# A change to a kernel

A Trainium2 kernel in raw Bass. Each change is traced through the code before it is run; then its result is given, and at the end why.

## The inputs

From the reference program:

~~~python
D_MODEL = 1024
BATCH = 1
SEQ = 2048
DEPTH = 1
CHUNK = 64
Q_BLOCK = 128
MIX_WIDTH = D_MODEL
DIFF_WIDTH = MIX_WIDTH // 2
HGRN_WIDTH = MIX_WIDTH - DIFF_WIDTH
DIFF_HEAD_DIM = 64
DIFF_HEADS = DIFF_WIDTH // (2 * DIFF_HEAD_DIM)
HGRN_EXPAND = 128
HGRN_HEADS = HGRN_WIDTH // HGRN_EXPAND
HGRN_DK = HGRN_EXPAND
HGRN_DV = HGRN_WIDTH // HGRN_HEADS
D_FF = ((8 * D_MODEL + 3 * 256 - 1) // (3 * 256)) * 256
NORM_EPS = 1e-6
IN_WIDTHS = (
    2 * DIFF_HEADS * DIFF_HEAD_DIM,
    2 * DIFF_HEADS * DIFF_HEAD_DIM,
    DIFF_HEADS * 2 * DIFF_HEAD_DIM,
    HGRN_HEADS * HGRN_DK,
    HGRN_HEADS * HGRN_DK,
    HGRN_HEADS * HGRN_DV,
    HGRN_HEADS * HGRN_DV,
)
D_IN = sum(IN_WIDTHS)
SPLIT_POINTS = tuple(int(v) for v in np.cumsum(IN_WIDTHS)[:-1])
kernel_name = "hymba_diffattn_hgrn2_trunk"
_drawn_inputs = setup_inputs
def setup_inputs(seed: int = 0) -> dict:
    key = jax.random.key(seed)
    ks = jax.random.split(key, 17)
    def normal(k, shape, scale):
        return jax.random.normal(k, shape, jnp.float32) * scale
    return {
        "x": normal(ks[0], (BATCH, SEQ, D_MODEL), 1.0),
        "attn_norm_g": 1.0 + normal(ks[1], (DEPTH, D_MODEL), 0.02),
        "w_in": normal(ks[2], (DEPTH, D_MODEL, D_IN), D_MODEL ** -0.5),
        "q_norm_g": 1.0 + normal(ks[3], (DEPTH, DIFF_HEAD_DIM), 0.02),
        "k_norm_g": 1.0 + normal(ks[4], (DEPTH, DIFF_HEAD_DIM), 0.02),
        "lambda_q1": normal(ks[5], (DEPTH, DIFF_HEAD_DIM), 0.1),
        "lambda_k1": normal(ks[6], (DEPTH, DIFF_HEAD_DIM), 0.1),
        "lambda_q2": normal(ks[7], (DEPTH, DIFF_HEAD_DIM), 0.1),
        "lambda_k2": normal(ks[8], (DEPTH, DIFF_HEAD_DIM), 0.1),
        "subln_g": 1.0 + normal(ks[9], (DEPTH, 2 * DIFF_HEAD_DIM), 0.02),
        "lower_bounds": normal(ks[10], (DEPTH, HGRN_HEADS * HGRN_DK), 0.1),
        "hgrn_norm_g": 1.0 + normal(ks[11], (DEPTH, HGRN_DV), 0.02),
        "w_out": normal(ks[12], (DEPTH, MIX_WIDTH, D_MODEL), MIX_WIDTH ** -0.5),
        "ffn_norm_g": 1.0 + normal(ks[13], (DEPTH, D_MODEL), 0.02),
        "w_gate": normal(ks[14], (DEPTH, D_MODEL, D_FF), D_MODEL ** -0.5),
        "w_up": normal(ks[15], (DEPTH, D_MODEL, D_FF), D_MODEL ** -0.5),
        "w_down": normal(ks[16], (DEPTH, D_FF, D_MODEL), D_FF ** -0.5),
    }
def setup_inputs(seed=0):
    import zlib
    import numpy as np
    out = dict(_drawn_inputs(seed))
    spreads = {}
    factors = {'q_norm_g': 4.432,
     'k_norm_g': 5.52,
     'lambda_q1': 8.0,
     'lambda_k2': 2.952,
     'subln_g': 4.934,
     'hgrn_norm_g': 6.869,
     'ffn_norm_g': 4.325}
    for name, (base, spread) in spreads.items():
        noise = np.random.default_rng([zlib.crc32(name.encode()), seed]).standard_normal(out[name].shape)
        drawn = base * np.exp(spread * noise) if base else spread * noise
        out[name] = __import__('jax').numpy.asarray(drawn.astype(out[name].dtype))
    for name, factor in factors.items():
        out[name] = (out[name] * factor).astype(out[name].dtype)
    return out
~~~

## The kernel

This version passes the check below. Parts that the changes do not touch are left out, as marked.

~~~python
import math
from contextlib import ExitStack
import concourse.bass as bass
from concourse import mybir
P = 128
D = 1024
SEQ = 2048
DH = 64
HEADS = 4
W = 512
D_FF = 2816
EPS = 1e-6
# ... lines 13 to 21 left out
KS = D // P
# ... lines 23 to 40 left out
class Alloc:
    used = 0
    def __init__(self, nc, ctx, prefix):
        self.nc, self.ctx, self.prefix = nc, ctx, prefix
    def place(self, name, shape, dt):
        size = -(-math.prod(shape[1:]) * (1 if dt == mybir.dt.uint8 else 4) // 32) * 32
        Alloc.used += size
        self.ctx.callback(Alloc.free, size)
        return self.ctx.enter_context(self.nc.sbuf_tensor(f"{self.prefix}_{name}", shape, dt))
    @staticmethod
    def free(size):
        Alloc.used -= size
    def sb(self, name, shape, dt=F32):
        gap = -Alloc.used % LINE
        if gap and math.prod(shape[1:]) * 4 >= LINE:
            self.place(f"{name}_gap", [P, gap // 4], F32)
        return self.place(name, shape, dt)
    def bank(self, name):
        return self.ctx.enter_context(self.nc.psum_tensor(f"{self.prefix}_{name}", [P, 512], F32))
    def sem(self, name):
        return self.ctx.enter_context(self.nc.semaphore(f"{self.prefix}_{name}"))
def make_constants(nc, ident, pair_sel, ones, eps):
    with ExitStack() as ctx:
        a = Alloc(nc, ctx, "const")
# ... lines 65 to 110 left out
    for at, k, f in ((AT_A21, 0, 1), (AT_A22, 1, 1), (AT_A11, 0, 0), (AT_A12, 1, 0)):
# ... lines 112 to 122 left out
    for at, src in zip((FF_S1, FF_S3, FF_S2, FF_S4), (ahead.ff_sum[:, 0, :], ahead.results[:, 1, :], ahead.ff_sum[:, 1, :], ahead.ff_sum[:, 2, :])):
        dst = ff[at][:, half * (SEQ // P // 4):(half + 1) * (SEQ // P // 4), q // 2, :]
        sp.dma_start(dst, src.rearrange("p (t n) -> p t n", n=P)).then_inc(ahead.ff_sums_stored, 16)
def sum_ff(nc, pool, ahead, done):
    a12, a21, a22, a11 = (ahead.results[:, n, :] for n in range(4))
    s1, s2, s4 = (ahead.ff_sum[:, n, :] for n in range(3))
    nc.gpsimd.tensor_tensor(s1, a21, a22, ALU.add).then_inc(ahead.ff_summed, 1)
    pool.wait_ge(ahead.ff_summed, done + 1)
    nc.gpsimd.tensor_tensor(a21, a11, a21, ALU.subtract).then_inc(ahead.ff_summed, 1)
    nc.gpsimd.tensor_tensor(s2, s1, a11, ALU.subtract).then_inc(ahead.ff_summed, 1)
    pool.wait_ge(ahead.ff_summed, done + 3)
    nc.gpsimd.tensor_tensor(s4, a12, s2, ALU.subtract).then_inc(ahead.ff_summed, 1)
def load_operand(sp, source, dst, sem):
    sp.dma_start(dst[:].bitcast(F32), source).then_inc(sem, 16)
class First:
    def __init__(self, a, landed, shared, lent):
        self.k_in, self.q_in, self.rf_in, self.rqk_in, self.small_in, self.last_value_stored = landed
        self.shared, self.lent = shared, lent
        queries = lent[:, 1, :].rearrange("p (w m n) -> p w m n", w=2, m=2)
        self.q_hl, self.q_lh = queries[:, 0], queries[:, 1]
        self.v = lent[:, 0, :].bitcast(F32).rearrange("p (t n) -> p t n", n=P)
        self.k = a.sb("k", [P, 2, TB], F32R)
        self.rf = a.sb("rf", [P, HEADS, TB])
        self.lams = a.sb("lams", [P, 4, DH])
        self.g_col, self.rg_col = a.sb("g_col", [P, 1]), a.sb("rg_col", [P, 1])
        self.lam_dots = a.sb("lam_dots", [P, 2])
        self.mask_rows = a.sb("mask_rows", [P, P // 2], F32R)
        self.mask_keys = a.sb("mask_keys", [P, P // 2], F32R)
    def rows(self, t):
        return self.shared[:, t, :].rearrange("p (h n) -> p h n", n=TB)
class Ahead:
    PLACES = 4
    def __init__(self, a, sems, shared, lent):
        self.w_in, self.f_in = sems[:FS // 2], sems[FS // 2:FS // 2 + 2]
        self.w_hi_made, self.w_lo_made, self.f_hi_made, self.f_lo_made, self.ff_summed, self.ff_sums_stored = sems[FS // 2 + 2:-3]
        self.stored = sems[-3:]
        self.full = a.sb("full", [P, OPERANDS + 1, HALF_SLABS, P])
        self.results = a.sb("results", [P, 4, TB])
        self.ff_sum = a.sb("ff_sum", [P, 4, TB])
        last_full = self.full[:].rearrange("p (a b) s n -> p a (b s n)", a=2)
        self.w_raw = [t.rearrange("p (j n) -> p j n", j=2) for t in (shared[:, 0, :], shared[:, 1, :], last_full[:, 0], last_full[:, 1])]
        slabs = FS // 2
        operand = [lent[:, i, 0:slabs * P].rearrange("p (s n) -> p s n", n=P) for i in range(3)]
        self.f_raw, self.f_hi, self.f_lo = operand[0].bitcast(F32), operand[1], operand[2]
        self.w_hi, self.w_lo = (lent[:, i, slabs * P:slabs * P + 512] for i in (1, 2))
        self.parts = (slice(0, slabs // 2 + 1), slice(slabs // 2 + 1, slabs))
    @staticmethod
    def sems_needed():
        return FS // 2 + 2 + 6 + 3
    def quarter(self, k):
        j, side = divmod(k // self.PLACES, 2)
        return self.w_raw[k % self.PLACES][:, j, side * 512:(side + 1) * 512]
# ... lines 175 to 188 left out
def load_keys(sp, mid, h, tokens, dst, sem):
    for part, name in ((slice(0, DH), "qk_hi"), (slice(DH, P), "qk_lo")):
        sp.dma_start(dst[part].bitcast(F32), head_rows(mid[name], h, W, tokens)).then_inc(sem, 16)
def load_features(sp, scratch, b, dst, sem):
    sp.dma_start(dst, scratch[:, b * TB:(b + 1) * TB].rearrange("(h p) n -> p h n", p=P)).then_inc(sem, 16)
def project(nc, x, attn_g, w_in, q_g, k_g, ident, pair_sel, eps, out, masks, early, lambdas, subln_g, hgrn_g, w_out,
            out_operands):
    KH = KS // 2
# ... lines 197 to 199 left out
    TOTAL = BLOCKS * UNITS
    GROUPS = BLOCKS * len(ORDER)
    SQUARE_UNIT, SCALE_UNIT = 4, 6
    FIRST_PIECE = 8
    SLABS = {8: (0, 1, 2), 10: (3, 4, 5), 12: (6, 7)}
    w_view = w_in.rearrange("(s p) n -> p s n", p=P)
    def kind(gi):
        return ORDER[gi % len(ORDER)]
    QK_GROUPS = [gi for gi in range(GROUPS) if kind(gi) in (Q, K)]
    HANDED = [gi for gi in range(GROUPS) if kind(gi) in (HQ, HG)]
    with ExitStack() as ctx:
        a = Alloc(nc, ctx, "proj")
        x_tok = early.shared[:].rearrange("p a (b n) -> p (a b) n", n=D)
        junk = a.sb("junk", [P, D])
        x_sumsq = a.sb("x_sumsq", [P, SUB])
        x_rms = a.sb("x_rms", [P, SUB])
        x_rrms = a.sb("x_rrms", [P, SUB])
        g_col = a.sb("g_col", [P, KS])
        qk_g = a.sb("qk_g", [P, 2])
        qk_gs = a.sb("qk_gs", [P, 2])
        warm = a.sb("warm", [P, 1])
        h_hi = [early.lent[:, 0:2].rearrange("p a (s n) -> p (a s) n", n=TB), a.sb("h_hi1", [P, KS, TB], F32R)]
        h_lo = [a.sb(f"h_lo{b}", [P, KS, TB], F32R) for b in range(2)]
        w_raw = [a.sb(f"w_raw{b}", [P, KH, W]) for b in range(2)]
        w_hi = [a.sb(f"w_hi{b}", [P, KH, W], F32R) for b in range(2)]
        w_lo = [a.sb(f"w_lo{b}", [P, KH, W], F32R) for b in range(2)]
        qk_sq = [a.sb(f"qk_sq{b}", [P, W]) for b in range(2)]
        qk_sumsq = a.sb("qk_sumsq", [P, SUB, W // DH])
        qk_rms = a.sb("qk_rms", [P, SUB, W // DH])
        qk_rrms = a.sb("qk_rrms", [P, SUB, W // DH])
        qk_norm = a.sb("qk_norm", [P, SUB, W])
        stage = [[a.sb(f"stage{b}{k}", [P, SUB, TB]) for k in range(2)] for b in range(2)]
        mask_work = a.sb("mask_work", [P, masks.shape[2]])
        prod = [a.bank(f"prod{t}") for t in range(SUB)]
        turned = [a.bank(f"turned{b}") for b in range(2)]
        qk_turned = [a.bank(f"qk_turned{b}") for b in range(2)]
        first_banks = (prod, (*turned, *qk_turned))
        mask_step = a.sem("mask_step")
        mask_rows_made = a.sem("mask_rows_made")
        small_made = a.sem("small_made")
        piece_in = a.sem("piece_in")
        piece_made = a.sem("piece_made")
        piece_stored = a.sem("piece_stored")
        copied = a.sem("copied")
        gains_in = a.sem("gains_in")
        qk_gains_in = a.sem("qk_gains_in")
        gain_scaled = a.sem("gain_scaled")
        x_in = [a.sem(f"x_in{t}") for t in range(SUB)]
        w_in_sem = [a.sem(f"w_in{b}") for b in range(2)]
# ... lines 249 to 275 left out
        def destinations(gi):
            tok = slice(gi // len(ORDER) * TB, (gi // len(ORDER) + 1) * TB)
            def features(name, row=0):
                return out[name][row:row + W, tok].rearrange("(t p) n -> p t n", p=P)
            def tokens(name):
                return out[name][tok, :].rearrange("(t p) n -> p t n", p=P)
            return {Q: lambda: [features("qk_hi"), features("qk_lo")], K: lambda: [features("qk_hi", W), features("qk_lo", W)],
# ... lines 283 to 294 left out
        def _(sp):
            def load_x(nb, t):
                sp.dma_start(x_tok[:, t, :], x[nb * TB + t * P:nb * TB + (t + 1) * P, :]).then_inc(x_in[t], 16)
            def load_w(n):
                g, half = divmod(n % UNITS, 2)
                src = w_view[:, half * KH:(half + 1) * KH, ORDER[g] * W:(ORDER[g] + 1) * W]
                sp.dma_start(w_raw[n % 2][:], src).then_inc(w_in_sem[n % 2], 16)
# ... lines 302 to 394 left out
        def _(act):
            def split_w(n):
# ... lines 397 to 401 left out
                nc.scalar.activation(w_hi[n % 2][:], w_raw[n % 2][:], ACT.Copy).then_inc(w_hi_made, 1)
# ... lines 403 to 409 left out
            def root_x(nb, tiles):
                act.wait_ge(squares_made, nb * SUB + tiles.stop)
                nc.scalar.activation(x_rms[:, tiles], x_sumsq[:, tiles], ACT.Sqrt, bias=eps[:], scale=1.0 / D).then_inc(x_rms_made, 1)
            def first_h_high(half, s):
                act.wait_ge(first_turned, half * KS + s // 2 * 2 + 2)
                src = first_banks[half][s // 2][:, s % 2 * 2 * P:(s % 2 + 1) * 2 * P]
                nc.scalar.activation(h_hi[0][:, s, half * 2 * P:(half + 1) * 2 * P], src, ACT.Copy,
                                     scale=g_col[:, s:s + 1]).then_inc(first_hi_made, 1)
            def h_high(nb, s):
                act.wait_ge(slab_turned, (nb - 1) * KS + s + 1)
                nc.scalar.activation(h_hi[nb % 2][:, s, :], turned[s % 2][:], ACT.Copy, scale=g_col[:, s:s + 1]).then_inc(h_hi_made, 1)
            def norm_high(gi):
# ... lines 422 to 426 left out
                for t in range(SUB):
                    act.wait_ge(norm_turned, T + t + 1)
                    dst = stage[gi % 2][0][:, :, t * P:(t + 1) * P].bitcast(F32R)
                    nc.scalar.activation(dst, qk_turned[t % 2][:].rearrange("p (c n) -> p c n", n=P), ACT.Copy,
                                         scale=gain).then_inc(norm_hi_made, 1)
            def finish(gi):
                first, second = stage[gi % 2]
                if kind(gi) in (Q, K):
                    T = QK_GROUPS.index(gi) * SUB
                    for t in range(SUB):
# ... lines 437 to 441 left out
                        nc.scalar.activation(qk_rms[:, t, :], qk_sumsq[:, t, :], ACT.Sqrt, bias=eps[:], scale=1.0 / DH).then_inc(rms_made, 1)
# ... lines 443 to 445 left out
                for t in range(SUB):
# ... lines 447 to 449 left out
                    elif kind(gi) == HF:
                        nc.scalar.activation(first[:, t, :], prod[t][:], ACT.Sigmoid)
                        nc.scalar.activation(second[:, t, :], prod[t][:], ACT.Sigmoid, scale=-1.0).then_inc(tile_read, 1)
# ... lines 453 to 487 left out
        def _(dve):
            def split_w(n):
                dve.wait_ge(w_hi_made, n + 1)
                nc.vector.tensor_tensor(w_lo[n % 2][:], w_raw[n % 2][:], w_hi[n % 2][:].bitcast(F32), ALU.subtract).then_inc(w_lo_made, 1)
# ... lines 492 to 521 left out
            def finish(gi):
                first, second = stage[gi % 2]
                if kind(gi) in (Q, K):
                    T = QK_GROUPS.index(gi) * SUB
                    for t in range(SUB):
# ... lines 527 to 534 left out
                        nc.vector.tensor_tensor(qk_norm[:, t, :].rearrange("p (h n) -> p h n", n=DH),
                                                prod[t][:].rearrange("p (h n) -> p h n", n=DH),
                                                qk_rrms[:, t, :].unsqueeze(2).to_broadcast([P, W // DH, DH]),
# ... lines 538 to 552 left out
                first_h_low(1, s)
            dve.wait_ge(qk_gains_in, 64)
            nc.vector.tensor_scalar(qk_gs[:, 0:1], qk_g[:, 0:1], DH ** -0.5, None, ALU.mult).then_inc(gain_scaled, 1)
            nc.vector.tensor_copy(qk_gs[:, 1:2], qk_g[:, 1:2]).then_inc(gain_scaled, 1)
            for n in range(TOTAL):
                b, u = divmod(n, UNITS)
                gi = n // 2
                if n + 1 < TOTAL:
                    split_w(n + 1)
                if n == 2:
                    dve.wait_ge(gain_scaled, 2)
                if n % 2 == 0 and gi and kind(gi - 1) in (Q, K):
                    norm_low(gi - 1)
                if b + 1 < BLOCKS:
                    if u == SCALE_UNIT:
                        scale_x(rooted(b + 1), b + 1, slice(0, SUB))
                    for s in SLABS.get(u, ()):
                        h_low(b + 1, s)
                if n % 2:
                    finish(gi)
            nc.vector.memset(early.mask_rows[:].bitcast(F32), 0.0).then_inc(mask_rows_made, 1)
            nc.vector.memset(early.mask_keys[:].bitcast(F32), 0.0).then_inc(mask_rows_made, 1)
            dve.wait_ge(mask_rows_made, 2)
            nc.vector.memset(early.mask_rows[0:1].bitcast(F32), 1.0).then_inc(mask_rows_made, 1)
            nc.vector.memset(early.mask_keys[0:1].bitcast(F32), MASKED).then_inc(mask_rows_made, 1)
            dve.wait_ge(early.small_in, 16 * 6)
            for n in range(2):
                lams = early.lams
                nc.vector.tensor_tensor_reduce(out=lams[:, 2 * n, :], in0=lams[:, 2 * n, :], in1=lams[:, 2 * n + 1, :], scale=1.0,
                                               scalar=0.0, op0=ALU.mult, op1=ALU.add,
                                               accum_out=early.lam_dots[:, n:n + 1]).then_inc(small_made, 1)
            nc.vector.tensor_scalar(early.g_col[:], early.g_col[:], 1.0 - LAM_INIT, None, ALU.mult).then_inc(small_made, 1)
            dve.wait_ge(mask_rows_made, 4)
            dve.wait_ge(small_made, 3)
        @block.tensor
        def _(pe):
            def first_turn(half):
                for t in range(2 * half, 2 * half + 2):
                    pe.wait_ge(x_scaled, t + 1)
                    for s in range(KS):
                        at = s % 2 * 2 * P + t % 2 * P
                        last = pe.transpose(first_banks[half][s // 2][:, at:at + P], x_tok[:, t, s * P:(s + 1) * P], ident[:])
                        if t % 2:
                            last.then_inc(first_turned, 1)
            def turn_slab(nb, s):
                if s == 0:
                    pe.wait_ge(x_scaled, (nb + 1) * SUB)
# ... lines 600 to 604 left out
            def turn_norm(gi, t):
# ... lines 606 to 609 left out
                for c in range(W // P):
# ... lines 611 to 613 left out
            for n in range(TOTAL):
                b, u = divmod(n, UNITS)
                gi, half = n // 2, n % 2
                hi, lo, wh, wl = h_hi[b % 2], h_lo[b % 2], w_hi[half], w_lo[half]
# ... lines 618 to 620 left out
                for t in range(SUB):
# ... lines 622 to 629 left out
                    for k in range(KH):
                        s = half * KH + k
# ... lines 632 to 652 left out
def mix_tokens(nc, mid, ident, eps, mask, mix, early, out_operands, first_full, first_full_in, first_b, first_b_in, first_hi, last_stored):
# ... lines 654 to 668 left out
    RING = 4
# ... lines 670 to 686 left out
    runs, at = {}, 0
# ... lines 688 to 750 left out
    with ExitStack() as ctx:
        a = Alloc(nc, ctx, "att")
# ... lines 753 to 758 left out
        mask_rows, mask_keys, lam_dots = early.mask_rows, early.mask_keys, early.lam_dots
# ... lines 760 to 776 left out
        ring = ctx.enter_context(nc.psum_tensor("att_ring", [P, RING * 512], F32))
        turned = [a.bank(f"turned{b}") for b in range(2)]
        out_bank = a.bank("out")
        r = Alloc(nc, ctx, "rec")
        rq, rk, rf = early.rows(0), early.rows(1), early.rf
        rv, rgate = (r.sb(n, [P, CH, W]) for n in ("v", "gate"))
# ... lines 783 to 786 left out
        ro = r.sb("o", [P, CH, W])
        ro_sq = r.sb("o_sq", [P, W])
# ... lines 789 to 793 left out
        fill_banks = [fill_bank[:], ring[:, SPARE * 512:(SPARE + 1) * 512]]
# ... lines 795 to 860 left out
        def _(sp):
# ... lines 862 to 873 left out
            def store(h, c):
# ... lines 875 to 878 left out
                else:
                    dst = mix[W + (c - TURNS) * P:W + (c - TURNS + 1) * P, h * TB:(h + 1) * TB]
# ... lines 881 to 985 left out
        def _(act):
            def exponentiate(s, m):
                b = s % 2
                for n, (bank, key, width) in enumerate(runs[s, m]):
                    act.wait_ge(max_made, 2 * s + m + 1)
                    nc.scalar.activation(expo[b][:, m, key:key + width], ring[:, bank * 512:bank * 512 + width], ACT.Exp,
# ... lines 992 to 999 left out
            def take_chunk(h, c):
# ... lines 1001 to 1007 left out
                nc.scalar.activation(staged_at(h, c), turned[slot % 2][:], ACT.Copy, scale=col[:]).then_inc(slot_taken, 1)
                act.wait_ge(slot_taken, slot + 1)
                act.sem_inc(staged, 1)
            def read_output(s):
                h, j = divmod(s, STEPS)
                act.wait_ge(group_used, WEIGH[s, groups_of(s) - 1] + 1)
                nc.scalar.activation(o_all[h % 2][:, j, :], out_bank[:, 0:P], ACT.Copy, scale=inv[:, s % 2, 0:1]).then_inc(o_read, 1)
# ... lines 1015 to 1033 left out
            def take_row_roots(h, first, end):
                act.wait_ge(o_squared, h * STEPS + end)
                nc.scalar.activation(o_rms[:, first:end], o_sumsq[:, first:end], ACT.Sqrt, bias=eps[:], scale=1.0 / P).then_inc(o_rms_made, 1)
            def take_roots(h, rows):
                act.wait_ge(r_summed, (h + 1) * CH)
                nc.scalar.activation(ro_rms[:], ro_sumsq[:].rearrange("p c h -> p (c h)"), ACT.Sqrt, bias=eps[:], scale=1.0 / C).then_inc(r_rms_made, 1)
                take_row_roots(h, 0, rows)
            def normalise(h, c):
                if c < TURNS:
                    act.wait_ge(o_rrms_made, h + 1)
                    for t in range(c * GROUP, (c + 1) * GROUP):
                        nc.scalar.activation(o_all[h % 2][:, t, :], o_all[h % 2][:, t, :], ACT.Copy, scale=o_rrms[:, t:t + 1]).then_inc(o_normed, 1)
                else:
# ... lines 1047 to 1049 left out
                    for t in range(CH):
                        part = ro[:, t, head * C:(head + 1) * C]
                        at = t * HEADS + head
                        nc.scalar.activation(part, part, ACT.Copy, scale=ro_rrms[:, at:at + 1]).then_inc(r_scaled, 1)
# ... lines 1054 to 1088 left out
        def _(dve):
            def maximum(s, m):
                b = s % 2
                n_runs, final = len(runs[s, m]), neg_max[:, b, m:m + 1]
                for n, (bank, key, width) in enumerate(runs[s, m]):
                    dve.wait_ge(scored, RUN_AT[s, m, n] + 1)
                    dst = run_neg_max[:, b, m, n:n + 1] if n_runs > 1 else final
                    last = nc.vector.tensor_reduce(dst, ring[:, bank * 512:bank * 512 + width], AX.X, ALU.max, negate=True)
# ... lines 1097 to 1213 left out
                    invert_last_roots()
                    normalise_late(LATE_CHUNKS[-1])
            dve.wait_ge(first_full_in, 64)
            nc.vector.tensor_tensor(first_full[:, AT_S1], first_full[:, AT_A21], first_full[:, AT_A22], ALU.add).then_inc(first_summed, 1)
            dve.wait_ge(first_summed, 1)
            nc.vector.tensor_tensor(first_full[:, AT_S2], first_full[:, AT_S1], first_full[:, AT_A11], ALU.subtract)
        @block.tensor
        def _(pe):
            def score(s, m):
                j = s % STEPS
                q, b = slice(j % GROUP * P, (j % GROUP + 1) * P), s // GROUP % 2
                for n, (bank, key, width) in enumerate(runs[s, m]):
                    if freed[s, m, n]:
                        pe.wait_ge(exp_made, freed[s, m, n])
                    if (s, m, n) == first_spare[s // STEPS]:
                        pe.wait_ge(fill_read, filled(s // STEPS, SPARE_FILLS - 1))
                    for k in range(key, key + width, 512):
                        wide = min(512, key + width - k)
                        at = bank * 512 + k - key
                        dst = ring[:, at:at + wide]
                        keys = k_rest[:, m, k - TB:k - TB + wide] if k >= TB else k_first[s // STEPS % 2][:, m, 0:wide]
                        pe.matmul(dst, q_hl[b][:, m, q], keys, start=True, stop=False)
                        if k + wide == (j + 1) * P:
                            pe.matmul(ring[0:P // 2, at + wide - P // 2:at + wide], mask_rows[:], mask_keys[:], start=False, stop=False, skip_group_check=True)
                        last = pe.matmul(dst, q_lh[b][:, m, q], keys, start=False, stop=True)
                    last.then_inc(scored, 1)
            def open_slot(slot):
                if slot >= 2:
                    pe.wait_ge(slot_taken, slot - 1)
            def turn(s, g):
                slot = SLOT["w", s, g]
                if g == 0:
                    pe.wait_ge(combined, s + 1)
                open_slot(slot)
                for t in range(tiles_in(s, g)):
                    key = (g * GROUP + t) * P
                    last = pe.transpose(turned[slot % 2][:, t * P:(t + 1) * P], expo[s % 2][:, 0, key:key + P], ident[:])
                last.then_inc(slot_turned, 1)
            def weigh(s, g):
                h, j = divmod(s, STEPS)
                pe.wait_ge(slot_taken, SLOT["w", s, g] + 1)
                if g == 0 and s:
                    pe.wait_ge(o_read, s)
                    pe.wait_ge(o_squared, s)
                for t in range(tiles_in(s, g)):
                    kt = g * GROUP + t
                    last = pe.matmul(out_bank[:, 0:P], wt[WEIGH[s, g] % WT][:, t * P:(t + 1) * P], v[h % 2][:, kt, :], start=kt == 0, stop=kt == j)
# ... lines 1261 to 1370 left out
def feed(nc, x, mix, ffn_g, w_gate, w_up, ident, eps, x_mid, out_operands, operands, ff, first_full, first_full_in,
         first_b, first_b_in, first_hi, mix_stored, ahead, w_down):
    PAIRS = FS // 2
    OUT_GROUPS = SEQ // P // 2
    PER_HALF = 2 * PAIRS
    GROUPS = OUT_GROUPS + 2 * PER_HALF
    STARTS = (0, OUT_GROUPS, OUT_GROUPS + PER_HALF)
    ENDS = (*STARTS[1:], GROUPS)
    PER_TURN = OUT_GROUPS // 2
    X, Y, Z, V = range(4)
    BANK_OF = (X, Y, Z, Y, V, X, V)
    TILE21, TILE11, TILE22, TILE12 = range(4)
    PLACE = {TILE21: (1, 0), TILE11: (0, 0), TILE22: (1, 1), TILE12: (0, 1)}
    with ExitStack() as ctx:
        a = Alloc(nc, ctx, "feed")
# ... lines 1386 to 1395 left out
        sumsq = a.sb("sumsq", [P, 2 * OUT_GROUPS])
        rms = a.sb("rms", [P, 2 * OUT_GROUPS])
        rrms = a.sb("rrms", [P, 2 * OUT_GROUPS])
# ... lines 1399 to 1441 left out
        def closes_set(g):
            return g + 1 in ENDS[:-1]
        def is_up(g):
            return g >= OUT_GROUPS and g % 2 == 1
        def ups_before(g):
            return max(0, g - OUT_GROUPS) // 2
        def place_of(g):
            return 1 if is_up(g) else 0
        def last_in_place(g):
            return g - 2 if g > OUT_GROUPS else g - 1
        def c21(g):
            return results[place_of(g)][:, 0, :]
        def c12(g):
            return results[place_of(g)][:, 1, :]
        def c22(g):
            return results[place_of(g)][:, 2, :]
        def ff11():
            return results[1][:, 3, :]
        def result(g, tile):
            return {TILE11: x_bank[g % 2][:], TILE12: c12(g), TILE21: c21(g), TILE22: c22(g)}[tile]
        def turns(g):
            return g - 1 if 0 < g <= OUT_GROUPS else None
        def turned_after(g):
            return (2, 3) if g < OUT_GROUPS else (3, 4)
        EARLY = {3: 0, 4: 1, 5: 2}
        EARLY_LOW = {3: 0, 5: 1, 6: 2}
        LATE = {0: (3,), 2: (4,), 3: (5,), 4: (6,)}
        @block.sync
        def _(sp):
            def load_a(g):
                if g >= 2:
                    sp.wait_ge(a_lo_made, 3 * (g - 1))
                if g < OUT_GROUPS:
                    load_quadrants(sp, mix, g, full[g % 2], full_in[g % 2])
                else:
                    load_quadrants(sp, (w_gate, w_up)[g % 2], (g - OUT_GROUPS) % PER_HALF // 2, full[g % 2], full_in[g % 2])
            def load_b(n, i):
                if n:
                    sp.wait_ge(prod_done, OPERANDS * (STARTS[n] - 1) + i + 1)
                    if i == 0:
                        sp.wait_ge(quads_stored, 16 * 3 * PER_TURN * n)
                        sp.wait_ge(t_stored, 16 * 4 * PER_TURN * n)
                    load_operand(sp, operands[n - 1, i], b_lo[i], b_in[i])
                else:
                    load_operand(sp, out_operands[i], b_lo[i], b_in[i])
            def load_x(g):
                for f in (1, 0):
# ... lines 1489 to 1492 left out
            def store_x(p):
                for f, tile in ((1, TILE22), (0, TILE12)):
# ... lines 1495 to 1508 left out
            def ff_place(g, at):
                half, q = divmod(g - OUT_GROUPS, PER_HALF)
                return ff[at][:, half * PER_TURN:(half + 1) * PER_TURN, q // 2, :]
            def store(g, tile):
                src = ff11() if tile == TILE11 else result(g, tile)
                at = {TILE11: FF_A11, TILE21: FF_A12, TILE22: FF_A22}[tile]
                sp.wait_ge(used, 4 * g + tile + 1)
                sp.dma_start(ff_place(g, at), src.rearrange("p (t n) -> p t n", n=P)).then_inc(stored[tile], 16)
            def store_sums(g):
                sp.wait_ge(ff_summed, 4 * (ups_before(g) + 1))
                store_ff_sums(sp, ff, g - OUT_GROUPS, ahead)
# ... lines 1520 to 1522 left out
            load_a(1)
            load_x(0)
            sp.dma_start(g_col[:], ffn_g.rearrange("(s p) -> p s", p=P), allow_slow_non_contiguous=True).then_inc(gains_in, 16)
            for g in range(GROUPS):
                p = turns(g)
                for pos in range(OPERANDS):
                    if closes_set(g) and pos:
                        load_b(set_of(g) + 1, pos)
                    if pos == 0:
                        if p is not None:
                            store_x(p)
                        if turns(g - 1) is not None:
                            store_t(turns(g - 1), 2, 4)
                        if p is None and g + 2 < GROUPS and not closes_set(g):
                            load_a(g + 2)
                        if g > OUT_GROUPS and is_up(g - 1):
                            store_sums(g - 1)
                        if closes_set(g):
                            load_b(set_of(g) + 1, 0)
                    if pos == 1 and p is not None:
                        if g < OUT_GROUPS:
                            load_x(g)
                        if not closes_set(g):
                            load_a(g + 2)
                    if pos == (4 if g < OUT_GROUPS else 5) and p is not None:
                        store_quads(p)
                    if pos == (5 if g < OUT_GROUPS else 6) and p is not None:
                        store_t(p, 0, 2)
                    if g == GROUPS - 1 and pos == 2:
                        sp.wait_ge(a_lo_made, 3 * (GROUPS - 1))
                        ahead.load_pieces(sp, w_down, (0, 1))
                        sp.wait_ge(prod_done, OPERANDS * g + 1)
                        for tile in range(3):
                            sp.wait_ge(stored[tile], 16 * PAIRS)
                        ahead.load_left(sp, ff)
                        sp.wait_ge(a_lo_made, 3 * GROUPS)
                        ahead.load_pieces(sp, w_down, (2, 3))
                    if pos == 5 and is_up(g):
                        store(g, TILE21)
                if is_up(g):
                    store(g, TILE11)
                    store(g, TILE22)
                if closes_set(g):
                    load_a(g + 2)
        @block.gpsimd
        def _(pool):
            def sums(g):
                pool.wait_ge(full_in[g % 2], 64 * (g // 2 + 1))
                sum_quadrants(nc, pool, full[g % 2], sums_made, 4 * (g - 1))
            def differences(p):
# ... lines 1573 to 1593 left out
            for g in range(GROUPS):
# ... lines 1595 to 1598 left out
                if turns(g) is not None:
                    differences(turns(g))
                if g > OUT_GROUPS and is_up(g - 1):
                    ff_sums(g - 1)
        @block.scalar
        def _(act):
# ... lines 1605 to 1615 left out
            def sigmoid(g, tile):
                if tile == TILE11:
                    act.wait_ge(prod_done, OPERANDS * g + 6)
                else:
                    act.wait_ge({TILE12: c12_made, TILE21: c21_made, TILE22: c22_made}[tile], g + 1)
                if g > OUT_GROUPS:
                    act.wait_ge(used, 4 * (g - 1) + tile + 1)
                else:
                    for f in range(2):
                        act.wait_ge(x_stored[f], 16 * OUT_GROUPS)
                    act.wait_ge(h_scaled, 2 * OUT_GROUPS)
                nc.scalar.activation(silu[:, tile, :], result(g, tile), ACT.Sigmoid).then_inc(sigmoid_made, 1)
            def copy_first(g):
                act.wait_ge(prod_done, OPERANDS * g + 1)
                if is_up(g) and g - 2 > OUT_GROUPS:
                    act.wait_ge(stored[TILE21], 16 * ups_before(g))
                    act.wait_ge(ff_summed, 4 * ups_before(g))
                elif is_up(g):
                    act.wait_ge(quads_stored, 16 * 3 * OUT_GROUPS)
                    act.wait_ge(t_stored, 16 * 4 * OUT_GROUPS)
# ... lines 1636 to 1638 left out
            def root(p, f, tile):
                n = 2 * p + f
                act.wait_ge(used, 4 * p + tile + 1)
                if p:
                    act.wait_ge(slab_turned, HALF_SLABS * p)
                nc.scalar.activation(h_tok[:, f, :], x_tok[:, f, :], ACT.Square, accum_out=sumsq[:, n:n + 1]).then_inc(squared, 1)
                act.wait_ge(squared, 2 * p + 2 - f)
                nc.scalar.activation(rms[:, n:n + 1], sumsq[:, n:n + 1], ACT.Sqrt, bias=eps[:], scale=1.0 / D).then_inc(rms_made, 1)
            def scale(p, f):
                n = 2 * p + f
                act.wait_ge(rrms_made, 2 * p + 2 - f)
                nc.scalar.activation(h_tok[:, f, :], x_tok[:, f, :], ACT.Copy, scale=rrms[:, n:n + 1]).then_inc(h_scaled, 1)
            def read_slab(p, s):
                act.wait_ge(slab_turned, HALF_SLABS * p + s + 1)
                if p and s == 0:
                    act.wait_ge(quads_stored, 16 * 3 * p)
                    act.wait_ge(t_stored, 16 * 4 * p)
                src = turned[s % 2][:].rearrange("p (k f n) -> p k f n", k=2, n=P)
                for k in range(2):
                    slab = k * HALF_SLABS + s
                    nc.scalar.activation(quads[:, k, :, s, :], src[:, k], ACT.Copy, scale=g_col[:, slab:slab + 1]).then_inc(slab_read, 1)
            high(0, 0)
            act.wait_ge(mix_stored, 16 * (2 * HEADS - 1))
            high_b(0, 1)
            high(0, 1)
            high_b(0, 2)
            for g in range(GROUPS):
                p = turns(g)
                for pos in range(OPERANDS):
                    if pos == 0:
                        if p == 0:
                            root(p, 1, TILE22)
                        if p is not None:
                            scale(p, 1)
                            root(p, 0, TILE12)
                            scale(p, 0)
                        if not opens_set(g):
                            high(g, 2)
                        if is_up(g):
                            sigmoid(g - 1, TILE12)
                    if pos == 1:
                        copy_first(g)
                        if g == 1:
                            act.wait_ge(gains_in, 16)
                    if opens_set(g):
                        for i in LATE.get(pos, ()):
                            if g == 0 or i > 3:
                                high_b(set_of(g), i)
                        if pos == 1:
                            high(g, 2)
                    if pos == 2 and not opens_set(g) and g + 1 < GROUPS:
                        high(g + 1, 0)
                    if pos == 4 and not opens_set(g) and g + 1 < GROUPS:
                        high(g + 1, 1)
                    if p is not None and pos - 1 in turned_after(g):
                        s = 2 * turned_after(g).index(pos - 1)
                        read_slab(p, s)
                        read_slab(p, s + 1)
                    if opens_set(g) and pos == 5:
                        high(g + 1, 0)
                    if g >= OUT_GROUPS and not is_up(g):
                        if pos == 5:
                            sigmoid(g, TILE21)
                            sigmoid(g, TILE11)
                        if pos == 6:
                            sigmoid(g, TILE22)
                    if closes_set(g) and pos == 6:
                        high_b(set_of(g) + 1, 3)
                    if pos == 6 and 0 < g < OUT_GROUPS:
                        root(g, 1, TILE22)
# ... lines 1709 to 1719 left out
        def _(dve):
# ... lines 1721 to 1728 left out
            def use(g, tile):
                if tile == TILE11:
                    dve.wait_ge(prod_done, OPERANDS * g + 6)
                else:
                    dve.wait_ge({TILE12: c12_made, TILE21: c21_made, TILE22: c22_made}[tile], g + 1)
                if g < OUT_GROUPS:
# ... lines 1735 to 1748 left out
            def make_u2(g):
# ... lines 1750 to 1753 left out
                elif g and not is_up(g):
                    dve.wait_ge(used, 4 * last_in_place(g) + TILE12 + 1)
                nc.vector.tensor_tensor(c12(g), y_bank[:], c21(g), ALU.add).then_inc(u2_made, 1)
            def make_v2(g):
                dve.wait_ge(prod_done, OPERANDS * g + 4)
                if is_up(g) and ups_before(g):
                    dve.wait_ge(stored[TILE22], 16 * ups_before(g))
                    dve.wait_ge(ff_summed, 4 * ups_before(g))
                elif g and not is_up(g):
                    dve.wait_ge(used, 4 * last_in_place(g) + TILE22 + 1)
# ... lines 1764 to 1775 left out
            def invert(p, f):
                n, done = 2 * p + f, 2 * p + 2 - f
                dve.wait_ge(rms_made, done)
                nc.vector.reciprocal(rrms[:, n:n + 1], rms[:, n:n + 1]).then_inc(rrms_made, 1)
            def use_first():
                for tile in (TILE21, TILE11, TILE22):
                    use(0, tile)
            def low_ahead():
                dve.wait_ge(prod_done, OPERANDS * (GROUPS - 1) + 3)
                for c, part in enumerate(ahead.parts):
                    dve.wait_ge(ahead.f_hi_made, c + 1)
                    nc.vector.tensor_tensor(ahead.f_lo[:, part, :], ahead.f_raw[:, part, :], ahead.f_hi[:, part, :].bitcast(F32),
                                            ALU.subtract).then_inc(ahead.f_lo_made, 1)
                dve.wait_ge(ahead.w_hi_made, 1)
                nc.vector.tensor_tensor(ahead.w_lo, ahead.quarter(0), ahead.w_hi.bitcast(F32), ALU.subtract).then_inc(ahead.w_lo_made, 1)
            low(0, 0)
            low_b(0, 1)
            low(0, 1)
            low_b(0, 2)
            for g in range(GROUPS):
                p = turns(g)
                for pos in range(OPERANDS):
                    if pos == 0:
                        if p:
                            invert(p, 1)
                        if g:
                            make_c12(g - 1)
                            if g == 1:
                                use_first()
                                invert(0, 1)
                            use(g - 1, TILE12)
                        if opens_set(g) and g:
                            low_b(set_of(g), 3)
                        if p is not None:
                            invert(p, 0)
                        if not opens_set(g):
                            low(g, 2)
                    if pos == 2:
                        make_u2(g)
                    if g == GROUPS - 1 and pos == 4:
                        low_ahead()
                    if pos == 4:
                        make_v2(g)
                        make_c21(g)
                    if opens_set(g):
                        for i in LATE.get(pos, ()):
                            if g == 0 or i > 3:
                                low_b(set_of(g), i)
                        if pos == 1:
                            low(g, 2)
                    if pos == 2 and not opens_set(g) and g + 1 < GROUPS:
                        low(g + 1, 0)
                    if pos == 4 and not opens_set(g) and g + 1 < GROUPS:
                        low(g + 1, 1)
                    if pos == 5:
                        make_c22(g)
                    if opens_set(g) and pos == 5:
                        low(g + 1, 0)
                    if pos == 5 and g:
                        use(g, TILE21)
                    if pos == 6 and g:
                        use(g, TILE11)
                        use(g, TILE22)
# ... lines 1839 to 1843 left out
            use(GROUPS - 1, TILE12)
        @block.tensor
        def _(pe):
# ... lines 1847 to 1861 left out
            for g in range(GROUPS):
                n, p = set_of(g), turns(g)
                banks = (x_bank[g % 2], y_bank, z_bank, v_bank)
                for pos in range(OPERANDS):
# ... lines 1866 to 1885 left out
                    for s in range(HALF_SLABS):
                        hi, lo = right(b_hi[pos], n, s), right(b_lo[pos], n, s)
                        pe.matmul(dst, a_hi[:, pos, s, :], hi, start=opens and s == 0, stop=False, skip_group_check=True)
                        pe.matmul(dst, a_hi[:, pos, s, :], lo, start=False, stop=False, skip_group_check=True)
                        last = pe.matmul(dst, a_lo[:, pos, s, :], hi, start=False, stop=s == HALF_SLABS - 1, skip_group_check=True)
                    last.then_inc(prod_done, 1)
                    if p is not None and pos in turned_after(g):
                        s = 2 * turned_after(g).index(pos)
                        turn_slab(p, s)
                        turn_slab(p, s + 1)
def down(nc, ff, w_down, x_mid, y, stored, ahead):
    PAIRS = SEQ // P // 2
    SLABS = FS // 2
# ... lines 1899 to 1902 left out
    RAWS = 5
# ... lines 1904 to 1910 left out
    with ExitStack() as ctx:
        a = Alloc(nc, ctx, "down")
        w_raw = [*ahead.w_raw, *(a.sb(f"w_raw{b}", [P, 2, D])[:] for b in range(ahead.PLACES, RAWS))]
        w_hi, w_lo = ([[first, *(t[:, k, :] for k in range(SLABS - 1))], [u[:, k, :] for k in range(SLABS)]]
                      for first, t, u in ((ahead.w_hi, a.sb("w_hi0", [P, SLABS - 1, COLS], F32R), a.sb("w_hi1", [P, SLABS, COLS], F32R)),
                                          (ahead.w_lo, a.sb("w_lo0", [P, SLABS - 1, COLS], F32R), a.sb("w_lo1", [P, SLABS, COLS], F32R))))
# ... lines 1917 to 1945 left out
        def raw_of(i):
# ... lines 1947 to 1949 left out
            return w_raw[places[i]][:, j, cols]
# ... lines 1951 to 1969 left out
        def _(sp):
            def load_w(i):
# ... lines 1972 to 1976 left out
                sp.dma_start(w_raw[places[i]][:, j, cols], w_view[:, k, j, cols]).then_inc(w_in[places[i]], 16)
# ... lines 1978 to 2020 left out
        def _(pool):
            def sums(i):
                o = i // SLABS
                r = w_raw[places[i]]
# ... lines 2025 to 2070 left out
        def _(dve):
            def split_w(i):
                o, k = divmod(i, SLABS)
                dve.wait_ge(w_hi_made, i + 1)
                nc.vector.tensor_tensor(w_lo[o % 2][k], raw_of(i), w_hi[o % 2][k].bitcast(F32),
# ... lines 2076 to 2125 left out
        def _(pe):
            for n in range(STEPS):
                o, q = divmod(n, PAIRS)
                hi, lo, wh, wl, dst = f_hi[n % 2], f_lo[n % 2], w_hi[o % 2], w_lo[o % 2], prod[q][:]
# ... lines 2130 to 2134 left out
                for s in range(SLABS):
# ... lines 2136 to 2140 left out
                    pe.matmul(dst, hi[:, s, :], wh[s], start=opens and s == 0, stop=False, skip_group_check=True)
                    pe.matmul(dst, hi[:, s, :], wl[s], start=False, stop=False, skip_group_check=True)
                    last = pe.matmul(dst, lo[:, s, :], wh[s], start=False, stop=closes and s == SLABS - 1, skip_group_check=True)
                last.then_inc(tile_done, 1)
def hybrid_trunk_kernel(nc, x, attn_norm_g, w_in, q_norm_g, k_norm_g, lambda_q1, lambda_k1, lambda_q2, lambda_k2,
# ... lines 2146 to 2148 left out
    mid = {
        "qk_hi": scratch("qk_hi", (2 * W, SEQ)), "qk_lo": scratch("qk_lo", (2 * W, SEQ)),
        "v": scratch("v", (SEQ, W)),
        "hq": scratch("hq", (W, SEQ)), "hf": scratch("hf", (W, SEQ)), "hk": scratch("hk", (W, SEQ)),
        "hv": scratch("hv", (SEQ, W)), "hgate": scratch("hgate", (SEQ, W)),
# ... lines 2154 to 2159 left out
    with ExitStack() as ctx:
        a = Alloc(nc, ctx, "all")
# ... lines 2162 to 2170 left out
        with ExitStack() as whole:
            lending = Alloc(nc, whole, "lend")
# ... lines 2173 to 2176 left out
            with ExitStack() as both:
                early = First(Alloc(nc, both, "early"), early_in, shared, lent)
                masks = Alloc(nc, both, "level").sb("masks", [P, LOW_LEVELS + 1, HEADS // 2 * TB // 2], mybir.dt.uint8)
# ... lines 2180 to 2185 left out
            ahead = Ahead(Alloc(nc, whole, "ahead"), ahead_sems, shared, lent)
# ... lines 2187 to 2210 left out
~~~

## The check

Each version is built for the chip and then run in the instruction-level simulator with its race detector on. The run must end, and the outputs must be finite and agree with the reference within bounds. A version can fail by a data race, a semaphore race, a deadlock, NaN or inf, wrong values, a read of memory that it has not written, or a refusal by the build. The simulator fills memory that was never written with NaN and refuses most reads of bytes that still belong to an earlier tile.

## Change 1, to the kernel above

~~~diff
--- before.py
+++ after.py
@@ -220,9 +220,11 @@
         warm = a.sb("warm", [P, 1])
         h_hi = [early.lent[:, 0:2].rearrange("p a (s n) -> p (a s) n", n=TB), a.sb("h_hi1", [P, KS, TB], F32R)]
         h_lo = [a.sb(f"h_lo{b}", [P, KS, TB], F32R) for b in range(2)]
-        w_raw = [a.sb(f"w_raw{b}", [P, KH, W]) for b in range(2)]
+        with ExitStack() as early_ctx:
+            e = Alloc(nc, early_ctx, "projraw")
+            w_raw = [e.sb(f"w_raw{b}", [P, KH, W]) for b in range(2)]
+        w_lo = [a.sb(f"w_lo{b}", [P, KH, W], F32R) for b in range(2)]
         w_hi = [a.sb(f"w_hi{b}", [P, KH, W], F32R) for b in range(2)]
-        w_lo = [a.sb(f"w_lo{b}", [P, KH, W], F32R) for b in range(2)]
         qk_sq = [a.sb(f"qk_sq{b}", [P, W]) for b in range(2)]
         qk_sumsq = a.sb("qk_sumsq", [P, SUB, W // DH])
         qk_rms = a.sb("qk_rms", [P, SUB, W // DH])
~~~

### Trace

1. The diff has one hunk, in `project`.
   - `w_raw` (two tensors `[P, KH, W]`, fp32) moves from `a` to a new allocator `e` on `early_ctx`, whose `with` block ends right after the list is built.
   - `w_lo` (two `[P, KH, W]`, F32R) is now allocated directly after that block, before `w_hi`.
   - Only the placement comment-free lines change: no loop, wait or increment is touched.

2. Sizes. KH = KS // 2 = 4 and W = 512, so each tensor holds 4 * 512 * 4 = 8192 bytes per partition. Both `w_raw` and both `w_lo` are this size, 16384 bytes per pair.

3. What does closing `early_ctx` do? `place` enters `nc.sbuf_tensor(...)` on the context, and leaving it deallocates the tensor; `Alloc.free` also subtracts the size from `Alloc.used`. The Python list `w_raw` survives and later closures still use it. Any line gap placed by `e.sb` is freed too, and `a.sb("w_lo0")` sees the same `Alloc.used`, so it places an equal gap. With the freed space reused, `w_lo[0]` gets the bytes of `w_raw[0]` and `w_lo[1]` those of `w_raw[1]`. Space falls by 16 KiB, so no space question arises.

4. Does the subtraction itself break? DVE runs `nc.vector.tensor_tensor(w_lo[n % 2][:], w_raw[n % 2][:], w_hi[n % 2][:].bitcast(F32), ALU.subtract)`. For n = 0 the output and in0 are the same addresses with the same pattern. Each element is read before its own result is written, and `tensor_tensor` never splits one tensor over two ports, by the Trainium skill's VectorE page. In place is harmless here, and the operand types are unchanged.

5. Does ACT lose its source? `nc.scalar.activation(w_hi[n % 2][:], w_raw[n % 2][:], ACT.Copy).then_inc(w_hi_made, 1)` reads the raw half, and DVE waits `dve.wait_ge(w_hi_made, n + 1)` before overwriting it. For n = 0, 1 and the last unit alike, that wait orders the ACT read before the DVE write.

6. Who reads `w_lo` afterwards? PE takes `w_lo[half]` with `half = n % 2` for unit n, through four token tiles, each running `for k in range(KH)`. The slot must therefore hold the low part from the subtraction until the last matmul group of unit n.

7. Who writes the slot next? SP runs `sp.dma_start(w_raw[n % 2][:], src).then_inc(w_in_sem[n % 2], 16)`. Units 0 and 1 land before their splits, which is fine. Unit 2 goes into `w_raw[0]`, now the bytes of `w_lo[0]`, while PE may still be multiplying unit 0. Unit 3 does the same to slot 1 for unit 1, and a middle unit n + 2 does it to unit n.

8. What holds `load_w(2)` back? `load_w` contains no wait. Its call sites lie in the omitted lines after it, so their wait cannot be read. In the layout before the change, the last reader of `w_raw[0]` is the DVE subtraction, counted by `w_lo_made`; PE never reads `w_raw`. A wait on w_lo_made reaching 1 is all that the raw buffer needed. Such a wait opens at exactly the moment PE becomes able to start on `w_lo[0]`. Only a wait from which PE's finished products follow would cover the new sharing, and no printed line shows SP having one.

9. Does `w_hi_made` protect it from the other side? ACT's `split_w(2)` must follow PE's use of `w_hi[0]`, but it comes after the DMA has landed, so it orders ACT and DVE writes and not the DMA write. The Trainium skill's DMA page puts the ordering available in semaphore waits made by the issuing sequencer before dispatch; nothing printed orders this DMA after PE's reads.

10. Size of the window: unit 0 has four token tiles times four k slabs of several 512-wide matmuls, and the DMA moves 1 MiB. An early landing would put raw weights where PE expects residuals, so values could also be wrong, but the unordered pair is reported first.

11. Other places: `w_hi` only moves in the address order. NaN and unwritten reads do not arise, since each slot is written by DMA before ACT reads it.

12. Weighing. The DMA write of unit n + 2 against PE's read of `w_lo` for unit n is the leading fault, with the omitted SP wait as the remaining doubt. A refusal over use after the context closes is possible but unsupported by the printed lines. Forecast: a data race.

Verdict before the run: it fails with a data race (chance of passing: 7 in 100).

### Result

The version failed with a data race.

~~~text
RaceCondition: Single-core race (core 0)
READ(proj_w_lo0) without proper synchronization with prior op WRITE(projraw_w_raw0) that updates proj_w_in0 to 32, but this READ only waited on proj_w_in0 >= 16. The prior op is SDMA packets on HWDGE queue of SP (qSPDynamicHW) engines 0,1,2,3,4,5,6,7,8,9,10,11,12,13,14,15 (#11 on engine 0).
Prior Instruction I-93 :  SP DMACopy wait:S[proj_w_lo_made]>=1 out=[dt.float32@projraw_w_raw0_set:[[2048, 128], [512, 4], [1, 512]]] in=[dt.float32@in_w_in_dram_set+512:[[3584, 128], [458752, 4], [1, 512]]] queue=qSPDynamicHW mode=Copy oob_is_err=True cce_op=AluOpType.bypass single_packet=False ant_dge_precooked=True  update:S[proj_w_in0]+=16
Current Instruction I-1845 :  PE Matmult out=[dt.float32@proj_prod0_set:[[512, 128], [1, 512]]] in=[dt.float32r@proj_w_lo0_set:[[2048, 128], [1, 512]], dt.float32r@lend_lent_set:[[6144, 128], [1, 128]]] start_tensor_calc=False stop_tensor_calc=False tile_size=(128, 128) tile_position=(0, 0) 
~~~

## Trying a fix

Steps 7 and 8 found it: I-93 is `load_w(2)` under `w_lo_made` >= 1, and I-1845 is PE reading `proj_w_lo0`. A repair must order reuse after PE. Three shared slots let `w_hi_made` >= n do so, since reusing `w_hi` likely waits for PE on unit n - 3.

~~~diff
--- before.py
+++ after.py
@@ -223,6 +223,6 @@
         with ExitStack() as early_ctx:
             e = Alloc(nc, early_ctx, "projraw")
-            w_raw = [e.sb(f"w_raw{b}", [P, KH, W]) for b in range(2)]
-        w_lo = [a.sb(f"w_lo{b}", [P, KH, W], F32R) for b in range(2)]
+            w_raw = [e.sb(f"w_raw{b}", [P, KH, W]) for b in range(3)]
+        w_lo = [a.sb(f"w_lo{b}", [P, KH, W], F32R) for b in range(3)]
         w_hi = [a.sb(f"w_hi{b}", [P, KH, W], F32R) for b in range(2)]
         qk_sq = [a.sb(f"qk_sq{b}", [P, W]) for b in range(2)]
@@ -301,5 +301,7 @@
                 g, half = divmod(n % UNITS, 2)
                 src = w_view[:, half * KH:(half + 1) * KH, ORDER[g] * W:(ORDER[g] + 1) * W]
-                sp.dma_start(w_raw[n % 2][:], src).then_inc(w_in_sem[n % 2], 16)
+                if n >= 3:
+                    sp.wait_ge(w_hi_made, n)
+                sp.dma_start(w_raw[n % 3][:], src).then_inc(w_in_sem[n % 2], 16)
             def store_last():
                 gi = GROUPS - 1
@@ -402,5 +404,5 @@
                 elif n >= 2:
                     act.wait_ge(tile_done, n // 2 * SUB)
-                nc.scalar.activation(w_hi[n % 2][:], w_raw[n % 2][:], ACT.Copy).then_inc(w_hi_made, 1)
+                nc.scalar.activation(w_hi[n % 2][:], w_raw[n % 3][:], ACT.Copy).then_inc(w_hi_made, 1)
             def square_x(nb, t):
                 act.wait_ge(x_in[t], 16 * (nb + 1))
@@ -491,5 +493,5 @@
             def split_w(n):
                 dve.wait_ge(w_hi_made, n + 1)
-                nc.vector.tensor_tensor(w_lo[n % 2][:], w_raw[n % 2][:], w_hi[n % 2][:].bitcast(F32), ALU.subtract).then_inc(w_lo_made, 1)
+                nc.vector.tensor_tensor(w_lo[n % 3][:], w_raw[n % 3][:], w_hi[n % 2][:].bitcast(F32), ALU.subtract).then_inc(w_lo_made, 1)
             def scale_x(step, nb, tiles):
                 dve.wait_ge(x_rms_made, step)
@@ -617,5 +619,5 @@
                 b, u = divmod(n, UNITS)
                 gi, half = n // 2, n % 2
-                hi, lo, wh, wl = h_hi[b % 2], h_lo[b % 2], w_hi[half], w_lo[half]
+                hi, lo, wh, wl = h_hi[b % 2], h_lo[b % 2], w_hi[half], w_lo[n % 3]
                 if u == 0 and b:
                     pe.wait_ge(h_lo_made, b * KS)
~~~

Load n now overwrites unit n - 3, and ACT's high part of unit n - 1 likely waited for PE to finish that unit. The shared area is 24 KiB per partition, against 16 KiB in the failing version and 32 KiB in separate buffers originally. The risks are a left-out use of either list, a weaker left-out PE wait, and a deadlock if SP issues something after this load that ACT needs earlier. A pass is more likely than not. Chance of passing: 73 in 100.

The patched version failed with a data race.

~~~text
RaceCondition: Single-core race (core 0)
WRITE(rec_score) without proper synchronization with prior op READ(proj_stage10) that updates all_early_last_value_stored to 16, but this WRITE only waited on all_early_last_value_stored >= 0. The prior op is SDMA packets on HWDGE queue of SP (qSPDynamicHW) engines 0,1,2,3,4,5,6,7,8,9,10,11,12,13,14,15 (#157 on engine 0).
Prior Instruction I-404 :  SP DMACopy wait:S[proj_tile_read]>=112 out=[dt.float32@v_set+983040:[[512, 128], [1, 512]]] in=[dt.float32@proj_stage10_set+1536:[[2048, 128], [1, 512]]] queue=qSPDynamicHW mode=Copy oob_is_err=True cce_op=AluOpType.bypass single_packet=False ant_dge_precooked=True  update:S[all_early_last_value_stored]+=16
Current Instruction I-5303 :  PL Memset out=[dt.float32@rec_score_set:[[2048, 128], [1, 2048]]] mode=Const constant=0  update:S[rec_scores_cleared]++1
~~~

### A second try, on top of the first

The run shows that the first fault is gone and that another, which it hid, now shows. I-404, an SP store of slab 3 of `proj_stage10`, waits for `tile_read` >= 112 and raises `all_early_last_value_stored` to 16. I-5303, Pool's memset of `rec_score`, has waited for 0 of it. Three shared slots in place of four lower `stage` by 8 KiB, so `rec_score` in `mix_tokens` now meets `stage[1][0]`; likely it did not before. The store outlives `project` by design, since `First` carries its semaphore on. A repair must order the store before new writers. A DVE wait at the end of `project`, beside its two closing waits, does so for every engine if the block's end joins them, as those waits suggest. Padding would give part of the saving back.

~~~diff
--- before.py
+++ after.py
@@ -589,4 +589,5 @@
             dve.wait_ge(mask_rows_made, 4)
             dve.wait_ge(small_made, 3)
+            dve.wait_ge(early.last_value_stored, 16)
         @block.tensor
         def _(pe):
~~~

SP issues the store inside this block, and nothing it needs follows DVE's closing waits, so the new wait should end. Its completion then precedes the end of the block and hence Pool's memset. The count of 16 comes from the message. Risks are another transfer left open by `project` that the lowered layout exposes, or a block end that does not pass DVE's wait on to Pool. Both look less likely than a pass. Chance of passing: 82 in 100.

The patched version passed the check.

The run confirms both patches together in the simulator; the patched version was not run on a chip. They cure both faults: a slot is loaded again only behind a later split, and the last value store ends before `project` does. Given up are 8 KiB of the 16 KiB saved, some load lead, and that store's overlap with what follows. ACT's wait `act.wait_ge(tile_done, n // 2 * SUB)` shows only in the first patch's context. Where PE raises `tile_done`, the branch before that `elif`, and whether the block's end joins the engines lie in left-out lines, so both patches rest on guesses there. The second try says that the first fault hid the second, which no run shows: in the version of change 1 `stage` lay 8 KiB lower still, so its bytes could meet other tensors. The DVE wait holds back all that follows `project`; a wait before Pool's memset would be narrower.

## Why change 1 failed

The rule is from the Trainium skill's DMA page: ordering comes from the semaphore the issuing engine waits on before dispatch. Before the change, the separate storage of `w_raw` and `w_lo` protected the load. The second fault follows the same rule from the other end: a store may still be reading its source when nothing orders its completion before a new writer, and moving a buffer can put such a writer on those bytes. The first fault could give wrong results on a chip too, since wrong low parts could reach the products (not run).

The trace in hindsight. The forecast was right. The overlap found in step 3, with steps 7 and 8, decided it, and these hold. Step 8 could not read SP's wait, which lies in left-out lines, and reasoned from what the raw buffer needed; the message prints exactly `S[proj_w_lo_made]>=1`, settling that doubt and the one left in step 12. Step 3's overlap, inferred from the allocator, is confirmed by the named pair. Step 12's possible refusal for use after closing did not happen, since the run reached the simulator. Step 3 saw no space question in the smaller total, but the first try's run showed that lowered addresses matter to `mix_tokens`; the patched version needed a second wait for that. Step 11 missed the same thing: it says that `w_hi` moves, but in change 1 `w_hi` keeps its address, with 16 KiB placed before it as before, while `qk_sq` and the tensors placed after it, `stage` among them, move down by 16 KiB.

To carry over. When a buffer's allocation scope is shortened while later code still uses it, find which tensor takes its bytes and check that each load's wait also covers that tensor's last reader, not only the old buffer's. Then check which transfers are still open on the tensors whose addresses moved, and on the bytes that a moved tensor takes.
